# A change to a kernel

A Trainium2 kernel in Tile for eight cores. Each change is traced through the code before it is run; then its result is given, and at the end why.

## The inputs

From the reference program:

~~~python
D_MODEL = 1024
BATCH = 1
SEQ = 512
DEPTH = 2
N_A_LAYERS = DEPTH // 2
N_B_LAYERS = DEPTH - N_A_LAYERS
EPS = 1e-6
GLA_HEADS = 4
GLA_DK = D_MODEL // 2
GLA_DV = D_MODEL
GLA_HK = GLA_DK // GLA_HEADS
GLA_HV = GLA_DV // GLA_HEADS
GLA_GATE_RANK = 16
GLA_GATE_NORM = 16.0
GLA_CHUNK = 64
GLA_IN = 2 * GLA_DK + 2 * GLA_DV + GLA_GATE_RANK
FOX_HD = 64
FOX_HEADS = D_MODEL // FOX_HD
FOX_QBLOCK = 128
FOX_FGATE_BIAS = 2.0
PEER_HEADS = 8
PEER_NKEYS = 128
PEER_EXPERTS = PEER_NKEYS * PEER_NKEYS
PEER_TOPK = 16
PEER_DQ = 256
PEER_TOKBLOCK = 128
kernel_name = "yoco_gla_fox_peer_adaln"
F32 = jnp.float32
_drawn_inputs = setup_float32
def setup_float32(seed: int = 0) -> dict:
    key = jax.random.key(0)
    ks = jax.random.split(key, 21)
    def nrm(k, shape, scale):
        return jax.random.normal(k, shape, F32) * scale
    NA, NB, D = N_A_LAYERS, N_B_LAYERS, D_MODEL
    return {
        'x': nrm(ks[0], (BATCH, SEQ, D), 1.0),
        'c': nrm(ks[1], (BATCH, D), 1.0),
        'mod_w': nrm(ks[2], (DEPTH, D, 6 * D), 0.5 * D ** -0.5),
        'mod_b': nrm(ks[3], (DEPTH, 6 * D), 0.02),
        'gla_w_in': nrm(ks[4], (NA, D, GLA_IN), D ** -0.5),
        'gla_w_gate2': nrm(ks[5], (NA, GLA_GATE_RANK, GLA_DK), GLA_GATE_RANK ** -0.5),
        'gla_b_gate': nrm(ks[6], (NA, GLA_DK), 0.02),
        'gla_o_norm': 1.0 + nrm(ks[7], (NA, GLA_HV), 0.02),
        'gla_w_out': nrm(ks[8], (NA, GLA_DV, D), GLA_DV ** -0.5),
        'kv_mod_w': nrm(ks[9], (D, 2 * D), 0.5 * D ** -0.5),
        'kv_mod_b': nrm(ks[10], (2 * D,), 0.02),
        'fox_w_kvf': nrm(ks[11], (D, 2 * D + FOX_HEADS), D ** -0.5),
        'fox_b_f': FOX_FGATE_BIAS + nrm(ks[12], (FOX_HEADS,), 0.1),
        'fox_k_norm': 1.0 + nrm(ks[13], (FOX_HD,), 0.02),
        'fox_w_qg': nrm(ks[14], (NB, D, 2 * D), D ** -0.5),
        'fox_q_norm': 1.0 + nrm(ks[15], (NB, FOX_HD), 0.02),
        'fox_w_out': nrm(ks[16], (NB, D, D), D ** -0.5),
        'peer_w_q': nrm(ks[17], (DEPTH, D, PEER_HEADS * PEER_DQ), D ** -0.5),
        'peer_sub_keys': nrm(ks[18], (DEPTH, PEER_HEADS, 2, PEER_NKEYS, PEER_DQ // 2), (PEER_DQ // 2) ** -0.5),
        'peer_u': nrm(ks[19], (DEPTH, PEER_EXPERTS, D), D ** -0.5),
        'peer_v': nrm(ks[20], (DEPTH, PEER_EXPERTS, D), PEER_HEADS ** -0.5),
    }
def setup_float32(seed=0):
    import zlib
    import numpy as np
    out = dict(_drawn_inputs(seed))
    spreads = {}
    factors = {'gla_b_gate': 4.718,
     'gla_o_norm': 3.425,
     'kv_mod_b': 5.52,
     'fox_b_f': 49.448,
     'fox_k_norm': 8.0,
     'fox_q_norm': 8.0}
    for name, (base, spread) in spreads.items():
        noise = np.random.default_rng([zlib.crc32(name.encode()), seed]).standard_normal(out[name].shape)
        drawn = base * np.exp(spread * noise) if base else spread * noise
        out[name] = jnp.asarray(drawn.astype(out[name].dtype))
    for name, factor in factors.items():
        out[name] = (out[name] * factor).astype(out[name].dtype)
    return out
def setup_inputs():
    return {k: jnp.asarray(v).astype(jnp.bfloat16) for k, v in setup_float32(0).items()}
~~~

## The kernel

This version passes the check below. Parts that the changes do not touch are left out, as marked.

~~~python
from concourse import mybir
import concourse.bass as bass
import concourse.tile as tile
from concourse.kernels.custom_comms.mesh import (
    tile_mesh_alltoall_device,
    tile_mesh_allgather_device,
    tile_mesh_einops_device,
)
GROUPS = [list(range(8))]
BF = mybir.dt.bfloat16
F32 = mybir.dt.float32
I32 = mybir.dt.int32
A = mybir.AluOpType
AF = mybir.ActivationFunctionType
AX = mybir.AxisListType
EPS = 1e-6
ALL8 = ("core_a", "core_b", "hbm")
TB = 16
NB = 64 // TB
LOGEXP = "natural_log_exp_and_others"
def input_shard_spec():
    return {
        "peer_u": (None, ALL8, None),
        "peer_v": (None, ALL8, None),
# ... lines 25 to 30 left out
    }
def kernel(tc, ins, outs):
    nc = tc.nc
    pid = nc.partition_id()
    V, S, PE, PL = nc.vector, nc.scalar, nc.tensor, nc.gpsimd
    def a2a(o, i, stream=None):
        tile_mesh_alltoall_device(tc, o, i, replica_groups=GROUPS, stream=stream)
    def ag(o, i, stream=None):
        tile_mesh_allgather_device(tc, o, i, "R p f -> S p R f", replica_groups=GROUPS, stream=stream)
# ... lines 40 to 56 stand in the diff
        S.preload_act_table_set(LOGEXP)
        c8 = C.tile([8, 128], BF, name="c8")
# ... lines 59 to 93 stand in the diff
        PL.affine_select(out=ident[:], in_=ident[:], compare_op=A.not_equal, fill=1.0, base=0, pattern=[[-1, 128]], channel_multiplier=1)
        tri = C.tile([128, 128], F32, name="tri")
        PL.memset(tri[:], 1.0)
        PL.affine_select(out=tri[:], in_=tri[:], compare_op=A.is_ge, fill=0.0, base=0, pattern=[[1, 128]], channel_multiplier=-1)
        mneg = C.tile([128, 128], BF, name="mneg")
        PL.memset(mneg[:], 0.0)
        PL.affine_select(out=mneg[:], in_=mneg[:], compare_op=A.is_ge, fill=-1e30, base=0, pattern=[[-1, 128]], channel_multiplier=1)
        ones = C.tile([128, 128], BF, name="ones")
        V.memset(ones[:], 1.0)
        bones = C.tile([128, 128], BF, name="bones")
        V.memset(bones[:], 0.0)
        V.memset(bones[0:64, 0:64], 1.0)
        V.memset(bones[64:128, 64:128], 1.0)
        smask = C.tile([128, 4, 128], BF, name="smask")
        V.memset(smask[:], 1.0)
        V.memset(smask[:, :, 0:1], 0.0)
        epst = C.tile([128, 1], F32, name="epst")
        V.memset(epst[:], EPS)
        iot = C.tile([128, 128, TB], BF, name="iot")
        PL.iota(iot[:], pattern=[[1, 128], [0, TB]], base=0, channel_multiplier=0, allow_small_or_imprecise_dtypes=True)
# ... lines 114 to 123 stand in the diff
        t = tp("tp_c")
        PE.transpose(t[:, 0:8], c8[:], ident[0:8, 0:8])
        cT = C.tile([128, 8], BF, name="cT")
        V.tensor_copy(cT[:], t[:, 0:8])
        t = tp("tp_b")
        PE.transpose(t[:, 0:112], mb[:], ident[0:112, 0:112])
        mbT = C.tile([128, 112], F32, name="mbT")
        V.tensor_copy(mbT[:], t[:, 0:112])
        modv = C.tile([128, 112], F32, name="modv")
        msA = C.tile([128, 2], F32, name="msA")
        mrA = C.tile([128, 8, 2], F32, name="mrA")
        p = mm("mpA")
        for j in range(2):
            for k in range(8):
                PE.matmul(p[:, j:j + 1], mwA[:, k, j * 128:(j + 1) * 128], cT[:, k:k + 1], start=(k == 0), stop=(k == 7))
        V.tensor_copy(msA[:], p[:, 0:2])
        ag(mrA[:], msA[:])
        V.tensor_tensor(modv[:, 0:16], mrA[:].rearrange("p a b -> p (a b)"), mbT[:, 0:16], A.add)
# ... lines 142 to 156 stand in the diff
                    PE.transpose(t[:, kk * 512 + i * 128:kk * 512 + (i + 1) * 128], xs[i][:, k * 128:(k + 1) * 128], ident[:])
            for kk in range(2):
                k = k2 * 2 + kk
                if kk == 0:
                    V.tensor_scalar(hT[:, k, :], t[:, kk * 512:(kk + 1) * 512], modv[:, 8 + k:9 + k], modv[:, k:k + 1], A.mult, A.add)
                else:
                    S.activation(hT[:, k, :], t[:, kk * 512:(kk + 1) * 512], AF.Identity, scale=modv[:, 8 + k:9 + k], bias=modv[:, k:k + 1])
        def proj(name, w, c0, c1, rhs):
            p = mm(name)
            for k in range(8):
                PE.matmul(p[0:c1 - c0, :], w[:, k, c0:c1], rhs(k), start=(k == 0), stop=(k == 7))
            return p
        def proj_tok(name, w, c0, lhs):
            p = mm(name)
            for i in range(4):
                for k in range(8):
                    PE.matmul(p[:, i * 128:(i + 1) * 128], lhs(k, i), w[:, k, c0:c0 + 128], start=(k == 0), stop=(k == 7))
            return p
        rh = lambda k: hT[:, k, :]
        pglow = proj("pglow", gw, 512, 528, rh)
        glow = sc("glow", BF)[0:16]
        V.tensor_copy(glow, pglow[0:16, :])
# ... lines 179 to 184 stand in the diff
            S.activation(az, zb, AF.Abs)
            S.activation(az, az, AF.Exp, scale=-1.0)
            S.activation(az, az, AF.Ln, bias=1.0)
            V.scalar_tensor_tensor(az, zb, 0.0, az, A.min, A.subtract)
            return az
        gk = log_sigmoid(zb, "gk")
        bb = SP.tile([128, 512], F32, name="bb", tag="s")
        V.tensor_tensor_scan(bb[:], smask[:].rearrange("p a b -> p (a b)"), gk, 0.0, A.mult, A.add)
        bq = bb[:].rearrange("p (a b) -> p a b", b=32)
        bc = bb[:].rearrange("p (a b) -> p a b", b=128)
        pk = proj("pk", gw, 128, 256, rh)
        pq = proj("pq", gw, 0, 128, rh)
        I16 = 1.0 / 16
        CL = 640.0
        dq = sc("dq")
        V.tensor_tensor(dq.rearrange("p (a b) -> p a b", b=32), bq, bq[:, :, 15:16].to_broadcast([128, 16, 32]), A.subtract)
        V.tensor_scalar(dq, dq, CL, None, A.min)
        S.activation(dq, dq, AF.Exp, scale=I16)
        qe = sc("qe", BF)
        V.scalar_tensor_tensor(qe, pq[:], 128.0 ** -0.5, dq, A.mult, A.mult)
        eb = sc("eb")
        S.activation(eb, bb[:], AF.Exp, scale=I16)
        qb = sc("qb", BF)
        V.scalar_tensor_tensor(qb, pq[:], 128.0 ** -0.5, eb, A.mult, A.mult)
        dl = sc("dl")
        V.tensor_tensor(dl.rearrange("p (a b) -> p a b", b=128), bc, bc[:, :, 127:128].to_broadcast([128, 4, 128]), A.subtract)
        S.activation(dl, dl, AF.Exp, scale=-I16)
        kd = sc("kd", BF)
        V.tensor_tensor(kd, pk[:], dl, A.mult)
# ... lines 214 to 224 stand in the diff
        pk4 = pk[:].rearrange("p (a b) -> p a b", b=128)
        for i in range(4):
            n = 32 * (i + 1)
            V.tensor_tensor(kh[:, :, OFF[i]:OFF[i] + n], dk[:, :, OFF[i]:OFF[i] + n], pk4[:, :, 0:n], A.mult)
        pv = proj_tok("pv", gw, 256, lambda k, i: hT[:, k, i * 128:(i + 1) * 128])
        vs = sc("vs", BF)
        S.copy(vs, pv[:])
        t = tp("tp_kd")
        for c in range(4):
            PE.transpose(t[:, c * 128:(c + 1) * 128], kd[:, c * 128:(c + 1) * 128], ident[:])
        kdT = sc("kdT", BF)
        V.tensor_copy(kdT, t[:, 0:512])
        pu = mm("pu")
        for c in range(3):
            PE.matmul(pu[:, c * 128:(c + 1) * 128], kdT[:, c * 128:(c + 1) * 128], vs[:, c * 128:(c + 1) * 128], start=True, stop=True)
# ... lines 240 to 242 left out
        S.copy(sb[:, 0:128], pu[:, 0:128])
        for c in range(1, 3):
            o = slice(c * 128, (c + 1) * 128)
            V.scalar_tensor_tensor(st[:, o], st[:, (c - 1) * 128:c * 128], dec[:, c, :], pu[:, o], A.mult, A.add)
            V.tensor_copy(sb[:, o], st[:, o])
        pa = mm("pa")
        for c in range(4):
            for i in range(4):
                n = 32 * (i + 1)
                o = c * 128 + i * 32
                PE.matmul(pa[0:n, o:o + 32], kh[:, c, OFF[i]:OFF[i] + n], qe[:, o:o + 32], start=True, stop=True)
        at = sc("at", BF)
        V.memset(at, 0.0)
        at4 = at.rearrange("p (a b) -> p a b", b=128)
        pa4 = pa[:].rearrange("p (a b) -> p a b", b=128)
        for i in range(4):
            n = 32 * (i + 1)
            V.tensor_tensor(at4[0:n, :, i * 32:i * 32 + 32], pa4[0:n, :, i * 32:i * 32 + 32], tri[0:n, i * 32:i * 32 + 32].unsqueeze(1).to_broadcast([n, 4, 32]), A.mult)
        po = mm("po")
        for c in range(4):
            o = slice(c * 128, (c + 1) * 128)
            PE.matmul(po[:, o], vs[:, o], at[:, o], start=True, stop=(c == 0))
            if c:
                PE.matmul(po[:, o], sb[:, (c - 1) * 128:c * 128], qb[:, o], start=False, stop=True)
        pg = proj("pg", gw, 384, 512, rh)
        def sigmoid(src, name, bias=None):
            s_ = sc(name)
            if bias is None:
                V.tensor_scalar(s_, src, -80.0, None, A.max)
            else:
                V.tensor_scalar(s_, src, bias, -80.0, A.add, A.max)
            S.activation(s_, s_, AF.Exp, scale=-1.0)
            V.tensor_scalar(s_, s_, 1.0, None, A.add)
            V.reciprocal(s_, s_)
            return s_
        sg = sigmoid(pg[:], "sg")
        V.scalar_tensor_tensor(sg, pg[:], vecf[:, 1:2], sg, A.mult, A.mult)
        osq = sc("osq", BF)
# ... lines 281 to 301 stand in the diff
            V.tensor_tensor(modv[:, o:o + n].rearrange("p (a b) -> p a b", b=w_), mrB[:, :, a:a + w_], mbT[:, o:o + n].rearrange("p (a b) -> p a b", b=w_), A.add)
        for o in (32, 56, 80, 104):
# ... lines 304 to 309 stand in the diff
        xT = XR.tile([128, 8, 64], F32, name="xT", tag="x")
# ... lines 311 to 318 stand in the diff
            ldw(wq[:], ins["peer_w_q"][l])
            keys = W.tile([128, 2, 128], BF, name="keys", tag="keys")
            nc.sync.dma_start(out=keys[:], in_=ins["peer_sub_keys"][l, 0].rearrange("h n d -> n h d"))
            t = tp("tp_k")
            for h in range(2):
                PE.transpose(t[:, h * 128:(h + 1) * 128], keys[:, h, :], ident[:])
# ... lines 325 to 346 stand in the diff
                for r in range(8):
                    PE.matmul(p[:, k * 64:(k + 1) * 64], wo[:, r, k * 128:(k + 1) * 128], rhs(r), start=(r == 0), stop=(r == 7))
            xn = XR.tile([128, 8, 64], F32, name=name, tag="x")
            V.tensor_tensor(xn[:], p[:].rearrange("p (a b) -> p a b", b=64), mod(g_off), A.mult)
            V.tensor_tensor(xn[:], xn[:], xin[:], A.add)
            return xn
        def rms(xn, name):
            sq = sc("sq" + name, BF)
            S.activation(sq, xn[:].rearrange("p a b -> p (a b)"), AF.Square)
            p = mm("pr" + name)
            for k in range(8):
                PE.matmul(p[:, 0:64], ones[:], sq[:, k * 64:(k + 1) * 64], start=(k == 0), stop=(k == 7))
            r = D.tile([128, 64], F32, name="rstd", tag="rstd")
            S.activation(r[:], p[:, 0:64], AF.Ln, bias=epst[:], scale=1.0 / 1024)
            S.activation(r[:], r[:], AF.Exp, scale=-0.5)
# ... lines 362 to 369 stand in the diff
        S.activation(ghs[:], ghs[:], AF.Ln, bias=epst[:], scale=1.0 / 256)
        S.activation(ghs[:], ghs[:], AF.Exp, scale=-0.5)
        ogn = C.tile([128, 8, 64], BF, name="ogn")
        V.tensor_tensor(
            ogn[:].rearrange("p (h two) t -> p h two t", two=2),
# ... lines 375 to 381 stand in the diff
            V.tensor_tensor(h3, xin[:], rb, A.mult)
            V.tensor_tensor(h3, h3, mod(sc_o), A.mult)
            h2 = D.tile([128, 512], BF, name="h2", tag="h2")
            V.tensor_tensor(h2[:].rearrange("p (a b) -> p a b", b=64), h3, mod(sh_o), A.add)
            ha = W.tile([128, 8, 512], BF, name="ha", tag="hT")
            ag(ha[:], h2[:])
# ... lines 388 to 394 stand in the diff
                if s == 0:
                    S.copy(q, p[:])
# ... lines 397 to 402 stand in the diff
                for i in range(4):
                    PE.matmul(p[:, i * 128:(i + 1) * 128], qs[s][:, i * 128:(i + 1) * 128], kT[:, s, :], start=True, stop=True)
                sx = sc("sx")
                V.scalar_tensor_tensor(sx.bitcast(I32).rearrange("p (a b) -> p a b", b=128), p[:].bitcast(I32).rearrange("p (a b) -> p a b", b=128), -128, ioti[:].unsqueeze(1).to_broadcast([128, 4, 128]), A.bitwise_and, A.bitwise_or)
                sy = sc("sy")
                for i in range(4):
                    sl = slice(i * 128, (i + 1) * 128)
                    V.max(VC[s][:, 0, i, 0:8], sx[:, sl])
                    V.match_replace(sy[:, sl], VC[s][:, 0, i, 0:8], sx[:, sl], -3e38)
# ... lines 412 to 414 left out
                V.tensor_scalar(VC[s][:, 1].rearrange("p a b -> p (a b)"), ci[:], 128.0 if s == 0 else 1.0, None, A.mult)
# ... lines 416 to 420 left out
            for (a0, na, nb) in ((0, 1, 16), (1, 1, 8), (2, 2, 5), (4, 4, 3), (8, 8, 1)):
                o = cd[:, :, off:off + na * nb].rearrange("p g (a b) -> p g a b", b=nb)
                V.tensor_tensor(o, v0_[:, :, a0:a0 + na].unsqueeze(3).to_broadcast([128, 8, na, nb]),
                                v1_[:, :, 0:nb].unsqueeze(2).to_broadcast([128, 8, na, nb]), A.add)
# ... lines 425 to 438 left out
            V.tensor_tensor(td[:], tv[:], tv[:, :, 0:1].to_broadcast([128, 4, 16]), A.subtract)
            S.activation(td[:], td[:], AF.Exp)
# ... lines 441 to 444 left out
            V.tensor_copy(trip[:, :, 0:2, :].rearrange("p i c k -> p c i k"), ii[:])
            zs = C.tile([128, 4], F32, name="zs", tag="zs")
            V.tensor_reduce(zs[:], td[:], axis=AX.X, op=A.add)
            V.reciprocal(zs[:], zs[:])
            V.tensor_tensor(trip[:, :, 2, :], td[:], zs[:].unsqueeze(2).to_broadcast([128, 4, 16]), A.mult)
            t = tp("tp_r")
            for i in range(4):
                PE.transpose(t[0:48, i * 128:(i + 1) * 128], trip[:, i].rearrange("p c k -> p (c k)"), ident[:])
            tT = C.tile([48, 512], BF, name="tT", tag="tT")
# ... lines 454 to 459 stand in the diff
                Pm = Q.tile([128, 128, TB], BF, name="Pm", tag="q")
                Qm = Q.tile([128, 128, TB], BF, name="Qm", tag="q")
                def bc3(c):
                    return rt[:, c, bs].unsqueeze(1).to_broadcast([128, 128, TB])
                V.tensor_tensor(Pm[:], iot[:], bc3(0), A.is_equal)
                V.tensor_tensor(Pm[:], Pm[:], bc3(2), A.mult)
                V.tensor_tensor(Qm[:], iot[:], bc3(1), A.is_equal)
                Gs = Q.tile([128, 8, 16, TB], BF, name="Gs", tag="q")
                for q in range(TB // 4):
                    p = mm("pG")
                    for j in range(4):
                        tt = q * 4 + j
# ... lines 472 to 501 stand in the diff
                            PE.matmul(p[:, kk * 128:(kk + 1) * 128], v[:, il, k * 128:(k + 1) * 128], Wb[:, il, :], start=(il == 0), stop=(il == 15))
                    S.copy(ys[:, :, hf * 4:hf * 4 + 4, :].rearrange("p s k t -> p k s t"), p[:].rearrange("p (k s t) -> p k s t", k=4, s=8))
                yr = D.tile([128, 8, 8 * TB], BF, name="yr", tag="yr")
                a2a(yr[:], ys[:].rearrange("p s k t -> p s (k t)"), stream="y")
                yf = D.tile([128, 8, TB], F32, name="yf", tag="yf")
                V.tensor_reduce(yf[:], yr[:].rearrange("p r (k t) -> p k t r", t=TB), axis=AX.X, op=A.add)
# ... lines 508 to 544 stand in the diff
        V.tensor_scalar(zf, pf[0:2, :], fb2[:], None, A.add)
        lf = log_sigmoid(zf, "lf", 2)
        one2 = sc("one2")[0:2]
        V.memset(one2, 1.0)
        cum = sc("cum")[0:2]
        V.tensor_tensor_scan(cum, one2, lf, 0.0, A.mult, A.add)
        cparts = []
        for j in range(3):
            cb = C.tile([2, 512], BF, name=f"cb{j}")
# ... lines 554 to 556 left out
            cparts.append(cb)
        def qk(name, c0, c1, bias, gain):
            p = proj("p" + name, fs, c0, c1, rh2)
            f = sc("f" + name)
            V.tensor_scalar(f, p[:], bias, None, A.add)
            sq = sc("q" + name, BF)
            S.activation(sq, f, AF.Square)
            ps = mm("ps" + name)
            PE.matmul(ps[:], bones[:], sq, start=True, stop=True)
            r = sc("r" + name)
            S.activation(r, ps[:], AF.Ln, bias=epst[:], scale=1.0 / 64)
            S.activation(r, r, AF.Exp, scale=-0.5)
            o = sc("o" + name, BF)
            V.scalar_tensor_tensor(o, f, gain, r, A.mult, A.mult)
            return o
        kn = qk("kn", 0, 128, fb[:, 0:1], vecf[:, 2:3])
        qn = qk("qn", 258, 386, fb[:, 1:2], vecf[:, 3:4])
        pv = proj("pvf", fs, 128, 256, rh2)
        vT = sc("vT", BF)
        V.tensor_scalar(vT, pv[:], fb[:, 3:4], None, A.add)
        t = tp("tp_v")
        for i in range(4):
            PE.transpose(t[:, i * 128:(i + 1) * 128], vT[:, i * 128:(i + 1) * 128], ident[:])
        vf = sc("vf", BF)
        V.tensor_copy(vf, t[:, 0:512])
# ... lines 582 to 610 stand in the diff
        fm = D.tile([128, 8, 64], BF, name="fm", tag="h2")
# ... lines 612 to 629 stand in the diff
~~~

## The check

Each version is built for the chip and then run in the instruction-level simulator with its race detector on. The run must end, and the outputs must be finite and agree with the reference within bounds. A version can fail by a data race, a semaphore race, a deadlock, NaN or inf, wrong values, a read of memory that it has not written, or a refusal by the build. The simulator fills memory that was never written with NaN and refuses most reads of bytes that still belong to an earlier tile. Tile gives a tile its slot at its first write; tiles of one tag take their slots in the order in which the code first writes them, while other ready work may be reordered; a deadlock over slots is found when the kernel is built. The race detector takes semaphore waits and drains, with what follows from them, as order. Queue order serves between TensorE's matmuls and transposes, except in the row-tile case below; on another engine it does not order a compute instruction's write after an earlier compute instruction's read, whatever the distance. It also counts as data races, when nothing orders them, two engines on one PSUM bank and 32-partition quadrant, reads included; two matmuls from different row tiles of one tiling mode into one bank and quadrant; and two Pool instructions in which different Q7 cores both read or both write the same 16 partitions, the cores being counted from each operand's start partition. A wait on an engine's compute instruction covers its earlier compute instructions. Most reads of SBUF or PSUM bytes last written under another tensor's name are refused, padding included.

## Change 1, to the kernel above

~~~diff
--- before.py
+++ after.py
@@ -40,17 +40,29 @@
     with (
         tc.sbuf_pool(name="c", bufs=1) as C,
         tc.sbuf_pool(name="w", bufs=1) as W,
-        tc.sbuf_pool(name="s", bufs=10) as SP,
+        tc.sbuf_pool(name="s", bufs=9) as SP,
         tc.sbuf_pool(name="d", bufs=2) as D,
-        tc.sbuf_pool(name="q", bufs=8) as Q,
+        tc.sbuf_pool(name="q", bufs=6) as Q,
+        tc.sbuf_pool(name="u", bufs=4) as UP,
         tc.sbuf_pool(name="r", bufs=3) as XR,
-        tc.psum_pool(name="mm", bufs=6) as PM,
-        tc.psum_pool(name="tp", bufs=2) as PT,
+        tc.psum_pool(name="mm", bufs=3) as PM,
+        tc.psum_pool(name="pa", bufs=2) as PA,
+        tc.psum_pool(name="tp", bufs=1) as PT,
+        tc.psum_pool(name="tu", bufs=2) as PU,
     ):
         def mm(name):
             return PM.tile([128, 512], F32, name=name, tag="mm")
+        def ma(name):
+            return PA.tile([128, 512], F32, name=name, tag="pa")
+        tph = PT.tile([128, 2, 512], BF, name="tph")
+        tpn = [0]
         def tp(name):
-            return PT.tile([128, 1024], BF, name=name, tag="tp")
+            tpn[0] ^= 1
+            return tph[:, tpn[0]]
+        def tu(name):
+            return PU.tile([128, 1024], BF, name=name, tag="tu")
+        def gate(dma, on):
+            tc.add_manual_dep(dma.ins, on.ins.name, mybir.DependencyInfo(mybir.DependencyClass.Sync, mybir.DependencyReason.DATA), reason="gate")
         def sc(name, dt=F32):
             t = SP.tile([128, 512], F32, name=name, tag="s")
             return t[:] if dt == F32 else t[:].bitcast(dt)[:, 0:512]
@@ -59,35 +71,42 @@
         nc.sync.dma_start(out=c8[:], in_=ins["c"][0].rearrange("(k p) -> k p", p=128))
         mwA = Q.tile([128, 8, 256], BF, name="mwA", tag="q")
         nc.sync.dma_start(out=mwA[:], in_=ins["mod_w"][0][:, bass.ds(pid * 256, 256)].rearrange("(k p) c -> p k c", p=128))
-        mb = C.tile([112, 128], BF, name="mb")
-        nc.sync.dma_start(out=mb[0:48, :], in_=ins["mod_b"][0].rearrange("(j p) -> j p", p=128))
-        nc.sync.dma_start(out=mb[48:96, :], in_=ins["mod_b"][1].rearrange("(j p) -> j p", p=128))
-        nc.sync.dma_start(out=mb[96:112, :], in_=ins["kv_mod_b"].rearrange("(j p) -> j p", p=128))
         xs = []
         for i in range(4):
             x = Q.tile([128, 1024], BF, name="x", tag="q")
             nc.sync.dma_start(out=x[:], in_=ins["x"][0, i * 128:(i + 1) * 128, :])
             xs.append(x)
+        mb = C.tile([112, 128], BF, name="mb")
+        nc.scalar.dma_start(out=mb[0:48, :], in_=ins["mod_b"][0].rearrange("(j p) -> j p", p=128))
+        nc.scalar.dma_start(out=mb[48:96, :], in_=ins["mod_b"][1].rearrange("(j p) -> j p", p=128))
+        nc.scalar.dma_start(out=mb[96:112, :], in_=ins["kv_mod_b"].rearrange("(j p) -> j p", p=128))
         wi = ins["gla_w_in"][0]
         gw = W.tile([128, 8, 528], BF, name="gw", tag="pw")
         def ldw(dst, src):
-            nc.sync.dma_start(out=dst, in_=src.rearrange("(k p) c -> p k c", p=128))
+            return nc.sync.dma_start(out=dst, in_=src.rearrange("(k p) c -> p k c", p=128))
         ldw(gw[:, :, 512:528], wi[:, 3072:3088])
         ldw(gw[:, :, 128:256], wi[:, bass.ds((pid // 2) * 128 + 512, 128)])
         ldw(gw[:, :, 0:128], wi[:, bass.ds((pid // 2) * 128, 128)])
-        ldw(gw[:, :, 256:384], wi[:, bass.ds(pid * 128 + 1024, 128)])
-        ldw(gw[:, :, 384:512], wi[:, bass.ds(pid * 128 + 2048, 128)])
         wg2 = C.tile([16, 128], BF, name="wg2")
         nc.sync.dma_start(out=wg2[:], in_=ins["gla_w_gate2"][0])
         vecs = C.tile([128, 4], BF, name="vecs")
         nc.sync.dma_start(out=vecs[:, 0:1], in_=ins["gla_b_gate"].rearrange("a p -> p a"))
         nc.sync.dma_start(out=vecs[:, 1:2], in_=ins["gla_o_norm"].rearrange("a p -> p a"))
+        ldw(gw[:, :, 256:384], wi[:, bass.ds(pid * 128 + 1024, 128)])
+        ldw(gw[:, :, 384:512], wi[:, bass.ds(pid * 128 + 2048, 128)])
+        mwB = []
+        for (l, o) in ((0, 2048), (0, 2304), (1, 0), (1, 256), (1, 512), (2, 0)):
+            w = Q.tile([128, 8, 256], BF, name="mwB", tag="q")
+            n = (512, 768, 256)[l]
+            src = ins["kv_mod_w"] if l == 2 else ins["mod_w"][l]
+            ldw(w[:], src[:, bass.ds(pid * n + o, 256)])
+            mwB.append(w)
         for h in range(2):
             nc.sync.dma_start(out=vecs[h * 64:h * 64 + 64, 2:3], in_=ins["fox_k_norm"].rearrange("(p a) -> p a", a=1))
             nc.sync.dma_start(out=vecs[h * 64:h * 64 + 64, 3:4], in_=ins["fox_q_norm"].rearrange("a p -> p a"))
         bf2 = C.tile([2, 1], BF, name="bf2")
         nc.sync.dma_start(out=bf2[:], in_=ins["fox_b_f"].rearrange("(p a) -> p a", a=1))
-        xo = Q.tile([64, 1024], BF, name="xo", tag="q")
+        xo = XR.tile([64, 1024], BF, name="xo", tag="x")
         nc.sync.dma_start(out=xo[:], in_=ins["x"][0, bass.ds(pid * 64, 64), :])
         ident = C.tile([128, 128], BF, name="ident")
         PL.memset(ident[:], 0.0)
@@ -114,10 +133,6 @@
         ioti = C.tile([128, 128], I32, name="ioti")
         PL.iota(ioti[:], pattern=[[1, 128]], base=0, channel_multiplier=0)
         vecf = C.tile([128, 4], F32, name="vecf")
-        V.tensor_copy(vecf[:], vecs[:])
-        V.tensor_scalar(vecf[:, 3:4], vecf[:, 3:4], 0.125, None, A.mult)
-        bff = C.tile([2, 1], F32, name="bff")
-        V.tensor_copy(bff[:], bf2[:])
         sel = C.tile([2, 2, 128], BF, name="sel")
         for h in range(2):
             V.tensor_scalar(sel[:, h, :], ident[0:2, h:h + 1].to_broadcast([2, 128]), -1.0, None, A.mult)
@@ -142,15 +157,18 @@
         V.tensor_scalar(modv[:, 8:16], modv[:, 8:16], 1.0, None, A.add)
         ssq = C.tile([128, 4], F32, name="ssq")
         for i in range(4):
-            junk = Q.tile([128, 1024], BF, name="junk", tag="q")
-            S.activation(junk[:], xs[i][:], AF.Square, accum_out=ssq[:, i:i + 1])
+            junk = SP.tile([128, 512], F32, name="junk", tag="s")[:].bitcast(BF)
+            if i % 2 == 0:
+                S.activation(junk, xs[i][:], AF.Square, accum_out=ssq[:, i:i + 1])
+            else:
+                V.scalar_tensor_tensor(junk, xs[i][:], 1.0, xs[i][:], A.mult, A.mult, accum_out=ssq[:, i:i + 1])
         S.activation(ssq[:], ssq[:], AF.Ln, bias=epst[:], scale=1.0 / 1024)
         S.activation(ssq[:], ssq[:], AF.Exp, scale=-0.5)
         for i in range(4):
             V.tensor_scalar(xs[i][:], xs[i][:], ssq[:, i:i + 1], None, A.mult)
         hT = W.tile([128, 8, 512], BF, name="hT", tag="hT")
         for k2 in range(4):
-            t = tp("tp_h")
+            t = tu("tp_h")
             for kk in range(2):
                 k = k2 * 2 + kk
                 for i in range(4):
@@ -179,6 +197,7 @@
         pz = mm("pz")
         PE.matmul(pz[:], wg2[:], glow, start=True, stop=True)
         zb = sc("zb")
+        V.tensor_copy(vecf[:, 0:2], vecs[:, 0:2])
         V.tensor_scalar(zb, pz[:], vecf[:, 0:1], None, A.add)
         def log_sigmoid(zb, name, np_=128):
             az = sc(name + "a")[0:np_]
@@ -214,11 +233,12 @@
         dec = C.tile([128, 4, 1], F32, name="dec")
         S.activation(dec[:], bc[:, :, 127:128], AF.Exp, scale=I16)
         OFF = [0, 32, 96, 192]
-        dk = W.tile([128, 4, 320], F32, name="dk", tag="Ag")
+        scr = W.tile([128, 8192], F32, name="scr", tag="v")
+        dk = scr[:, 0:1280].rearrange("p (a b) -> p a b", b=320)
         for i in range(4):
             n = 32 * (i + 1)
             V.tensor_tensor(dk[:, :, OFF[i]:OFF[i] + n], bc[:, :, 0:n], bc[:, :, 32 * i + 15:32 * i + 16].to_broadcast([128, 4, n]), A.subtract)
-        dkf = dk[:].rearrange("p a b -> p (a b)")
+        dkf = scr[:, 0:1280]
         V.tensor_scalar(dkf, dkf, -CL, None, A.max)
         S.activation(dkf, dkf, AF.Exp, scale=-I16)
         kh = W.tile([128, 4, 320], BF, name="kh")
@@ -281,21 +301,17 @@
         S.activation(osq, po[:], AF.Square)
         pss = mm("pss")
         PE.matmul(pss[:], ones[:], osq, start=True, stop=True)
-        gm = Q.tile([128, 8, 96], F32, name="gm", tag="q")
+        gm = scr[:, 1280:2048].rearrange("p (a b) -> p a b", b=96)
         V.tensor_tensor(gm[:, :, 0:32].bitcast(BF), po[:].rearrange("p (s t) -> p s t", t=64), sg.rearrange("p (s t) -> p s t", t=64), A.mult)
         S.copy(gm[:, :, 32:96], pss[:].rearrange("p (s t) -> p s t", t=64))
-        gr = Q.tile([128, 8, 96], F32, name="gr", tag="q")
-        a2a(gr[:], gm[:])
-        mwB = W.tile([128, 8, 1536], BF, name="mwB", tag="v")
-        ldw(mwB[:, :, 0:512], ins["mod_w"][0][:, bass.ds(pid * 512 + 2048, 512)])
-        ldw(mwB[:, :, 512:1280], ins["mod_w"][1][:, bass.ds(pid * 768, 768)])
-        ldw(mwB[:, :, 1280:1536], ins["kv_mod_w"][:, bass.ds(pid * 256, 256)])
+        gr = scr[:, 2048:2816].rearrange("p (a b) -> p a b", b=96)
+        a2a(gr, gm)
         msB = C.tile([128, 12], F32, name="msB")
         mrB = C.tile([128, 8, 12], F32, name="mrB")
-        p = mm("mpB")
+        p = ma("mpB")
         for j in range(12):
             for k in range(8):
-                PE.matmul(p[:, j:j + 1], mwB[:, k, j * 128:(j + 1) * 128], cT[:, k:k + 1], start=(k == 0), stop=(k == 7))
+                PE.matmul(p[:, j:j + 1], mwB[j // 2][:, k, j % 2 * 128:j % 2 * 128 + 128], cT[:, k:k + 1], start=(k == 0), stop=(k == 7))
         V.tensor_copy(msB[:], p[:, 0:12])
         ag(mrB[:], msB[:], stream="mods")
         for (o, n, a, w_) in ((16, 32, 0, 4), (48, 48, 4, 6), (96, 16, 10, 2)):
@@ -304,6 +320,10 @@
             V.tensor_scalar(modv[:, o:o + 8], modv[:, o:o + 8], 1.0, None, A.add)
         def mod(o):
             return modv[:, o:o + 8].unsqueeze(2).to_broadcast([128, 8, 64])
+        V.tensor_copy(vecf[:, 2:4], vecs[:, 2:4])
+        V.tensor_scalar(vecf[:, 3:4], vecf[:, 3:4], 0.125, None, A.mult)
+        bff = C.tile([2, 1], F32, name="bff")
+        V.tensor_copy(bff[:], bf2[:])
         t = tp("tp_x")
         for k in range(8):
             PE.transpose(t[:, k * 64:(k + 1) * 64], xo[:, k * 128:(k + 1) * 128], ident[0:64, 0:64])
@@ -311,8 +331,8 @@
         V.tensor_copy(xT[:], t[:, 0:512].rearrange("p (a b) -> p a b", b=64))
         def load_wo(src):
             w = W.tile([128, 8, 1024], BF, name="wo", tag="Ag")
-            for i in range(2):
-                nc.sync.dma_start(out=w[:, 4 * i:4 * i + 4, :], in_=src[512 * i:512 * (i + 1)].rearrange("(k p) c -> p k c", p=128))
+            for i in range(4):
+                nc.sync.dma_start(out=w[:, 2 * i:2 * i + 2, :], in_=src[256 * i:256 * (i + 1)].rearrange("(k p) c -> p k c", p=128))
             return w
         def load_route(l):
             wq = W.tile([128, 8, 256], BF, name="wq", tag="wq")
@@ -325,22 +345,32 @@
             kT = W.tile([128, 2, 128], BF, name="keysT", tag="keysT")
             V.tensor_copy(kT[:], t[:, 0:256].rearrange("p (a b) -> p a b", b=128))
             return wq, kT
-        def load_u(l):
-            uT = W.tile([128, 16, 8, 128], BF, name="uT", tag="uT")
+        def load_us(l):
+            res = []
             for q in range(8):
-                us = Q.tile([128, 2, 1024], BF, name="us", tag="q")
+                us = UP.tile([128, 2, 1024], BF, name="us", tag="us")
                 nc.sync.dma_start(out=us[:], in_=ins["peer_u"][l, q * 256:(q + 1) * 256].rearrange("(k p) d -> p k d", p=128))
+                res.append(us)
+            return res
+        def new_uT():
+            return W.tile([128, 16, 8, 128], BF, name="uT", tag="uT")
+        def trans_u(uT, uss, qs_):
+            for q in qs_:
                 for j in range(2):
-                    t = tp("tp_u")
+                    t = tu("tp_u")
                     for k in range(8):
-                        PE.transpose(t[:, k * 128:(k + 1) * 128], us[:, j, k * 128:(k + 1) * 128], ident[:])
-                    V.tensor_copy(uT[:, q * 2 + j].rearrange("p a b -> p (a b)"), t[:])
-            return uT
-        def load_v(l):
+                        PE.transpose(t[:, k * 128:(k + 1) * 128], uss[q][:, j, k * 128:(k + 1) * 128], ident[:])
+                    dst = uT[:, q * 2 + j].rearrange("p a b -> p (a b)")
+                    if j == 0:
+                        V.tensor_copy(dst, t[:])
+                    else:
+                        S.copy(dst, t[:])
+        def load_v(l, gates):
             v = W.tile([128, 16, 1024], BF, name="v", tag="v")
-            for q in range(4):
-                nc.sync.dma_start(out=v[:, q * 4:(q + 1) * 4, :], in_=ins["peer_v"][l, q * 512:(q + 1) * 512].rearrange("(k p) d -> p k d", p=128))
-            return v
+            def step(q):
+                d = nc.sync.dma_start(out=v[:, q * 2:(q + 1) * 2, :], in_=ins["peer_v"][l, q * 256:(q + 1) * 256].rearrange("(k p) d -> p k d", p=128))
+                return d
+            return v, step
         def out_proj(wo, rhs, g_off, xin, name):
             p = mm("p_" + name)
             for k in range(8):
@@ -362,8 +392,9 @@
             return r[:].unsqueeze(1).to_broadcast([128, 8, 64])
         wo0 = load_wo(ins["gla_w_out"][0])
         rt0 = load_route(0)
-        uT0 = load_u(0)
-        v0 = load_v(0)
+        us0 = load_us(0)
+        uT0 = new_uT()
+        trans_u(uT0, us0, range(8))
         grs = gr[:, :, 32:96].rearrange("p (h two) t -> p h two t", two=2)
         ghs = C.tile([128, 4, 64], F32, name="ghs")
         V.tensor_tensor(ghs[:], grs[:, :, 0, :], grs[:, :, 1, :], A.add)
@@ -375,7 +406,7 @@
             gr[:, :, 0:32].bitcast(BF).rearrange("p (h two) t -> p h two t", two=2),
             ghs[:].unsqueeze(2).to_broadcast([128, 4, 2, 64]), A.mult)
         x1 = out_proj(wo0, lambda r: ogn[:, r, :], 16, xT, "x1")
-        def peer(l, xin, wq, kT, uT, v, sh_o, sc_o, g_o, name):
+        def peer(l, xin, wq, kT, uT, vl, sh_o, sc_o, g_o, name, after_u, blk):
             rb = rms(xin, name)
             h2f = sc("h2f" + name)
             h3 = h2f.rearrange("p (a b) -> p a b", b=64)
@@ -388,7 +419,7 @@
             hk = ha[:].rearrange("p r (k t) -> p k r t", t=64)
             qs = []
             for s in range(2):
-                p = mm("pqr")
+                p = ma("pqr")
                 for k in range(8):
                     PE.matmul(p[:], wq[:, k, s * 128:(s + 1) * 128], hk[:, k], start=(k == 0), stop=(k == 7))
                 q = sc("qr", BF)
@@ -397,6 +428,16 @@
                 else:
                     V.tensor_copy(q, p[:])
                 qs.append(q)
+            Ag = W.tile([128, 16, 512], BF, name="Ag", tag="Ag")
+            v, vstep = vl
+            def u_phase():
+                for il in range(16):
+                    p = ma("pA")
+                    for k in range(8):
+                        PE.matmul(p[:], uT[:, il, k, :], hk[:, k], start=(k == 0), stop=(k == 7))
+                    g_ = S.activation(Ag[:, il, :], p[:], AF.Gelu)
+                    if vstep and il % 2 == 0:
+                        gate(vstep(il // 2), g_)
             VC = [C.tile([128, 2, 4, 16], F32, name=f"VC{s}", tag=f"VC{s}") for s in range(2)]
             for s in range(2):
                 p = mm("psr")
@@ -454,6 +495,9 @@
             V.tensor_copy(tT[:], t[0:48, 0:512])
             rt = D.tile([128, 3, 64], BF, name="rt", tag="rt")
             tile_mesh_einops_device(tc, rt[:], tT[:], rearrange="R (c k) (S t) -> S (R k) c t", sizes=dict(c=3, t=64), replica_groups=GROUPS)
+            u_phase()
+            S.preload_act_table_set(LOGEXP)
+            after_u()
             Gr = []
             for b in range(NB):
                 bs = slice(b * TB, (b + 1) * TB)
@@ -472,30 +516,22 @@
                         PE.matmul(p[:, j * 128:(j + 1) * 128], Qm[:, :, tt], Pm[:, :, tt], start=True, stop=True)
                     src = p[:].rearrange("p (t s i) -> p t s i", t=4, s=8)
                     dst = Gs[:, :, :, q * 4:q * 4 + 4].rearrange("p s i t -> p t s i")
-                    if q % 2:
-                        S.copy(dst, src)
-                    else:
-                        V.tensor_copy(dst, src)
+                    S.copy(dst, src)
                 g = D.tile([128, 8, 16 * TB], BF, name="Gr", tag="Gr")
                 a2a(g[:], Gs[:].rearrange("p s i t -> p s (i t)"), stream="g")
                 Gr.append(g)
-            Ag = W.tile([128, 16, 512], BF, name="Ag", tag="Ag")
-            for il in range(16):
-                p = mm("pA")
-                for k in range(8):
-                    PE.matmul(p[:], uT[:, il, k, :], hk[:, k], start=(k == 0), stop=(k == 7))
-                S.activation(Ag[:, il, :], p[:], AF.Gelu)
-            S.preload_act_table_set(LOGEXP)
             xn = XR.tile([128, 8, 64], F32, name="x_" + name, tag="x")
             for b in range(NB):
                 Wb = Q.tile([128, 16, 8 * TB], BF, name="Wb", tag="q")
-                V.tensor_tensor(
-                    Wb[:].rearrange("p i (r t) -> p i r t", t=TB),
-                    Gr[b][:].rearrange("p r (i t) -> p i r t", t=TB),
-                    Ag[:].rearrange("p i (r b t) -> p i b r t", r=8, t=TB)[:, :, b], A.mult)
+                for i4 in range(4):
+                    il4 = slice(i4 * 4, i4 * 4 + 4)
+                    V.tensor_tensor(
+                        Wb[:, il4].rearrange("p i (r t) -> p i r t", t=TB),
+                        Gr[b][:].rearrange("p r (i t) -> p i r t", t=TB)[:, il4],
+                        Ag[:].rearrange("p i (r b t) -> p i b r t", r=8, t=TB)[:, il4, b], A.mult)
                 ys = D.tile([128, 8, 8, TB], BF, name="ys", tag="ys")
                 for hf in range(2):
-                    p = mm("pY")
+                    p = ma("pY")
                     for kk in range(4):
                         k = hf * 4 + kk
                         for il in range(16):
@@ -508,37 +544,56 @@
                 bs = slice(b * TB, (b + 1) * TB)
                 V.tensor_tensor(yf[:], yf[:], mod(g_o)[:, :, 0:TB], A.mult)
                 V.tensor_tensor(xn[:, :, bs], yf[:], xin[:, :, bs], A.add)
+                blk(b, xn)
             return xn
-        x2 = peer(0, x1, rt0[0], rt0[1], uT0, v0, 24, 32, 40, "p0")
+        kvf = ins["fox_w_kvf"]
         fw = W.tile([128, 8, 514], BF, name="fw", tag="pw")
-        kvf = ins["fox_w_kvf"]
-        ldw(fw[:, :, 0:128], kvf[:, bass.ds(pid * 128, 128)])
-        ldw(fw[:, :, 128:256], kvf[:, bass.ds(pid * 128 + 1024, 128)])
-        ldw(fw[:, :, 256:258], kvf[:, bass.ds(pid * 2 + 2048, 2)])
-        ldw(fw[:, :, 258:386], ins["fox_w_qg"][0][:, bass.ds(pid * 128, 128)])
-        ldw(fw[:, :, 386:514], ins["fox_w_qg"][0][:, bass.ds(pid * 128 + 1024, 128)])
-        wo1 = load_wo(ins["fox_w_out"][0])
+        fb = C.tile([128, 4], F32, name="fb")
+        fb2 = C.tile([2, 1], F32, name="fb2")
         shv = C.tile([128, 2, 8], BF, name="shv")
-        V.tensor_copy(shv[:, 0, :], modv[:, 96:104])
-        V.tensor_copy(shv[:, 1, :], modv[:, 48:56])
-        p = mm("pfb")
-        for (c0, c1, o, m) in ((0, 128, 0, 0), (258, 386, 1, 1), (386, 514, 2, 1), (128, 256, 3, 0), (256, 258, 4, 0)):
-            for k in range(8):
-                PE.matmul(p[0:c1 - c0, o:o + 1], fw[:, k, c0:c1], shv[:, m, k:k + 1], start=(k == 0), stop=(k == 7))
+        hold = {}
+        def fox_weights():
+            ldw(fw[:, :, 0:128], kvf[:, bass.ds(pid * 128, 128)])
+            ldw(fw[:, :, 128:256], kvf[:, bass.ds(pid * 128 + 1024, 128)])
+            ldw(fw[:, :, 256:258], kvf[:, bass.ds(pid * 2 + 2048, 2)])
+            ldw(fw[:, :, 258:386], ins["fox_w_qg"][0][:, bass.ds(pid * 128, 128)])
+            ldw(fw[:, :, 386:514], ins["fox_w_qg"][0][:, bass.ds(pid * 128 + 1024, 128)])
+            V.tensor_copy(shv[:, 0, :], modv[:, 96:104])
+            V.tensor_copy(shv[:, 1, :], modv[:, 48:56])
+            p = mm("pfb")
+            for (c0, c1, o, m) in ((0, 128, 0, 0), (258, 386, 1, 1), (386, 514, 2, 1), (128, 256, 3, 0), (256, 258, 4, 0)):
+                for k in range(8):
+                    PE.matmul(p[0:c1 - c0, o:o + 1], fw[:, k, c0:c1], shv[:, m, k:k + 1], start=(k == 0), stop=(k == 7))
+            for k in range(8):
+                PL.tensor_scalar(fw[:, k, 0:258], fw[:, k, 0:258], modv[:, 104 + k:105 + k], None, A.mult)
+                PL.tensor_scalar(fw[:, k, 258:514], fw[:, k, 258:514], modv[:, 56 + k:57 + k], None, A.mult)
+            V.tensor_copy(fb[:], p[:, 0:4])
+            V.tensor_tensor(fb2[:], p[0:2, 4:5], bff[:], A.add)
+        xa = {}
+        def fox_blk(b, xc):
+            if b == 0:
+                xa["t"] = W.tile([128, 4, 8, 128], BF, name="xa", tag="hT")
+            if b == NB - 1:
+                hold["us1"] = load_us(1)
+                hold["wo1"] = load_wo(ins["fox_w_out"][0])
+                hold["rt1"] = load_route(1)
+            bs = slice(b * TB, (b + 1) * TB)
+            sq = D.tile([128, 8, TB], BF, name="sqb", tag="sqb")
+            S.activation(sq[:], xc[:, :, bs], AF.Square)
+            p = mm("prb")
+            for k in range(8):
+                PE.matmul(p[:, 0:TB], ones[:], sq[:, k, :], start=(k == 0), stop=(k == 7))
+            r = D.tile([128, TB], F32, name="rstdb", tag="rstdb")
+            S.activation(r[:], p[:, 0:TB], AF.Ln, bias=epst[:], scale=1.0 / 1024)
+            S.activation(r[:], r[:], AF.Exp, scale=-0.5)
+            xn = D.tile([128, 8, TB], BF, name="xnb", tag="xnb")
+            V.tensor_tensor(xn[:], xc[:, :, bs], r[:].unsqueeze(1).to_broadcast([128, 8, TB]), A.mult)
+            ag(xa["t"][:].rearrange("p b r f -> p r b f")[:, :, b], xn[:].rearrange("p k t -> p (k t)"), stream="x")
+        x2 = peer(0, x1, rt0[0], rt0[1], uT0, load_v(0, True), 24, 32, 40, "p0", fox_weights, fox_blk)
+        wo1 = hold["wo1"]
+        rt1 = hold["rt1"]
         fs = fw
-        for k in range(8):
-            V.tensor_scalar(fs[:, k, 0:258], fw[:, k, 0:258], modv[:, 104 + k:105 + k], None, A.mult)
-            V.tensor_scalar(fs[:, k, 258:514], fw[:, k, 258:514], modv[:, 56 + k:57 + k], None, A.mult)
-        fb = C.tile([128, 4], F32, name="fb")
-        V.tensor_copy(fb[:], p[:, 0:4])
-        fb2 = C.tile([2, 1], F32, name="fb2")
-        V.tensor_tensor(fb2[:], p[0:2, 4:5], bff[:], A.add)
-        rb = rms(x2, "f")
-        xn = D.tile([128, 512], BF, name="xn", tag="h2")
-        V.tensor_tensor(xn[:].rearrange("p (a b) -> p a b", b=64), x2[:], rb, A.mult)
-        xa = W.tile([128, 8, 512], BF, name="xa", tag="hT")
-        ag(xa[:], xn[:])
-        xk = xa[:].rearrange("p r (k t) -> p k r t", t=64)
+        xk = xa["t"][:].rearrange("p b r (k t) -> p k r b t", t=TB)
         rh2 = lambda k: xk[:, k]
         pf = proj("pf", fs, 256, 258, rh2)
         zf = sc("zf")[0:2]
@@ -582,29 +637,33 @@
         pgf = proj("pgf", fs, 386, 514, rh2)
         sgf = sigmoid(pgf[:], "sgf", fb[:, 2:3])
         osb = sc("osb", BF)
-        for i in range(4):
+        smx = C.tile([128, 8], F32, name="smx")
+        ssm = C.tile([128, 8], F32, name="ssm")
+        pof = PA.tile([128, 8, 64], F32, name="pof", tag="pa")
+        n_ = 0
+        for i in (3, 2, 1, 0):
             n = (i + 1) * 128
-            pof = mm("pof")
             for h in range(2):
+                j8 = i * 2 + h
                 hs = slice(h * 64, (h + 1) * 64)
                 p = mm("psc")
+                n_ += 1
                 PE.matmul(p[:, 0:n], qn[hs, i * 128:n], kn[hs, 0:n], start=True, stop=False)
                 for j in range(3):
                     PE.matmul(p[:, 0:n], sel[:, h, :], cparts[j][:, 0:n], start=False, stop=False)
                 PE.matmul(p[:, i * 128:n], ident[:], mneg[:], start=False, stop=True)
-                st2 = D.tile([128, 2], F32, name="st2", tag="st2")
-                V.tensor_reduce(st2[:, 0:1], p[:, 0:n], axis=AX.X, op=A.max, negate=True)
+                V.tensor_reduce(smx[:, j8:j8 + 1], p[:, 0:n], axis=AX.X, op=A.max, negate=True)
                 pe = sc("pe", BF)
-                S.activation(pe[:, 0:n], p[:, 0:n], AF.Exp, bias=st2[:, 0:1], accum_out=st2[:, 1:2])
+                S.activation(pe[:, 0:n], p[:, 0:n], AF.Exp, bias=smx[:, j8:j8 + 1], accum_out=ssm[:, j8:j8 + 1])
                 t = tp("tp_p")
                 for j in range(i + 1):
                     PE.transpose(t[:, j * 128:(j + 1) * 128], pe[:, j * 128:(j + 1) * 128], ident[:])
                 pT = sc("pT", BF)
                 V.tensor_copy(pT[:, 0:n], t[:, 0:n])
                 for j in range(i + 1):
-                    PE.matmul(pof[:, h * 64:(h + 1) * 64], pT[:, j * 128:(j + 1) * 128], vf[:, j * 128 + h * 64:j * 128 + h * 64 + 64], start=(j == 0), stop=(j == i))
-                V.reciprocal(st2[:, 1:2], st2[:, 1:2])
-                V.tensor_scalar(osb[:, i * 128 + h * 64:i * 128 + h * 64 + 64], pof[:, h * 64:(h + 1) * 64], st2[:, 1:2], None, A.mult)
+                    PE.matmul(pof[:, j8, :], pT[:, j * 128:(j + 1) * 128], vf[:, j * 128 + h * 64:j * 128 + h * 64 + 64], start=(j == 0), stop=(j == i))
+        V.reciprocal(ssm[:], ssm[:])
+        V.tensor_tensor(osb.rearrange("p (a b) -> p a b", b=64), pof[:], ssm[:].unsqueeze(2).to_broadcast([128, 8, 64]), A.mult)
         t = tp("tp_o")
         for i in range(4):
             PE.transpose(t[:, i * 128:(i + 1) * 128], osb[:, i * 128:(i + 1) * 128], ident[:])
@@ -612,18 +671,25 @@
         V.tensor_tensor(fm[:].rearrange("p a b -> p (a b)"), t[:, 0:512], sgf, A.mult)
         fr = C.tile([128, 8, 64], BF, name="fr")
         a2a(fr[:], fm[:])
-        rt1 = load_route(1)
-        uT1 = load_u(1)
-        v1 = load_v(1)
+        uT1 = new_uT()
+        trans_u(uT1, hold["us1"], range(8))
+        v1 = load_v(1, True)
+        for q in range(8):
+            v1[1](q)
         x3 = out_proj(wo1, lambda r: fr[:, r, :], 64, x2, "x3")
-        x4 = peer(1, x3, rt1[0], rt1[1], uT1, v1, 72, 80, 88, "p1")
-        xb = D.tile([128, 512], BF, name="xb", tag="h2")
-        V.tensor_copy(xb[:], x4[:].rearrange("p a b -> p (a b)"))
-        t = tp("tp_f")
-        for k in range(8):
-            PE.transpose(t[0:64, k * 128:(k + 1) * 128], xb[:, k * 64:(k + 1) * 64], ident[:])
-        xw = Q.tile([64, 1024], BF, name="xw", tag="q")
-        V.tensor_copy(xw[:], t[0:64, :])
-        xf = W.tile([64, 8, 1024], BF, name="xf", tag="Ag")
-        ag(xf[:], xw[:])
-        nc.sync.dma_start(out=outs[0][0].rearrange("(r t) d -> t r d", t=64), in_=xf[:])
+        of = {}
+        def out_blk(b, xc):
+            bs = slice(b * TB, (b + 1) * TB)
+            xb = D.tile([128, 8, TB], BF, name="xb", tag="xnb")
+            V.tensor_copy(xb[:], xc[:, :, bs])
+            t = tu("tp_f")
+            for k in range(8):
+                PE.transpose(t[0:TB, k * 128:(k + 1) * 128], xb[:, k, :], ident[:])
+            xw = Q.tile([TB, 1024], BF, name="xw", tag="q")
+            S.copy(xw[:], t[0:TB, :])
+            if b == 0:
+                of["t"] = W.tile([TB, 2, 8, 1024], BF, name="xf", tag="uT")
+            xfb = of["t"][:, b % 2]
+            ag(xfb, xw[:], stream="x")
+            nc.sync.dma_start(out=outs[0][0].rearrange("(r b t) d -> t b r d", r=8, t=TB)[:, b], in_=xfb)
+        peer(1, x3, rt1[0], rt1[1], uT1, (v1[0], None), 72, 80, 88, "p1", lambda: None, out_blk)
~~~

### Trace

1. The diff by hunk.
 - Pools: `s` 10→9, `q` 8→6, new `u` (4); PSUM becomes `mm` 3, `pa` 2, `tp` 1, `tu` 2. `tp()` alternates halves of one tile `tph`; `gate` adds a manual edge.
 - Loads: `mb` moves to the ACT queue, `mwB` becomes six `q` tiles, `xo` goes to tag `x`.
 - `vecf`/`bff` copies move later. `junk` moves to tag `s`, with two of the squares on VectorE.
 - `dk`, `gm`, `gr` become views of `scr`, tag `v`.
 - `load_u` splits into `load_us`/`trans_u`; `load_v` returns a `step`.
 - `peer`: `u_phase` comes before the G blocks, with `after_u` and `blk` callbacks; `Wb` is built in four parts.
 - Fox: weights are scaled on Pool, and the normalised x is gathered per block into `xa`.
 - Attention: one `pof` bank, with `smx`/`ssm` columns.
 - Output: per-block transpose, gather and store.

2. PSUM space. 3+2+1+2 = 8 banks. `tph` is 2·512·2 B = 2 KiB, one bank; `tu` is 1024·2 B, one bank; `pof` is 8·64·4 B, one bank. This is exactly the eight banks of the Trainium skill's PSUM page.

3. `return tph[:, tpn[0]]`. Could PE write half 1 while VectorE reads half 0 of the same bank? That would be a collision. Both halves belong to one tensor, and Tile serializes two engines on one bank within a tensor, so a semaphore stands between them. Widths: 8, 112, 512, 256 and 512 columns all fit in 512; the 1024-wide users (`tp_h`, `tp_u`, `tp_f`) moved to `tu`. Inputs with K of 8, 64, 112 and 128 all start at partition 0, so no second row tile enters the bank.

4. `mm` with 3 slots. First writes run …pk, pq, pv, pu, pa, po, pg, pss. pk is held until `kh`, and pq until `qb`; neither needs a later `mm` tile. po stays until `gm`, which needs `sg` and so pg; pss is the third. po+pg+pss = 3, so no cycle. In the G loop, pG is released by `S.copy`.

5. `s` with 9 slots. In the first mixer, around `at`, qe, qb, vs, kdT, `at` and the state tiles make about seven. In attention, kn, qn, vf and sgf stay, plus pe/pT in turn; `osb` is now first written after the loop. Nine suffices in the printed code.

6. `q` with 6 slots. mwA, four x and mwB0 fill it; mwB1 waits for mwA's matmuls and the rest for the `tp_h` transposes. No x reader waits on mwB. In `peer`, `Gr` has 2 buffers and four blocks: the all-to-all of block 2 waits for `Wb0` to read Gr0, and `Wb0` comes after Pm3, Qm3 and Gs3. Held at that point: Gs2 and Gs3. Pm/Qm are freed by the pG matmuls. Wb0 takes a free slot and releases Gr0.

7. `load_us` writes eight tiles over 4 slots. us4 waits for `trans_u` on q=0, which needs only us0, `ident`, a `tu` bank and uT. For layer 1, uT1 needs uT0 released, and its last reader is `u_phase` of layer 0. The later wo1 and route loads may be ordered ahead. No cycle.

8. Shared W tags. `v`: scr (32 KiB), v0 (32 KiB), v1. v0's first write waits for the last scr reader, `ogn`; nothing in `ogn` waits for v. `Ag`: wo0, Ag, wo1, Ag; wo1 is requested in `fox_blk(3)`, after Wb3's reads. `hT`: hT, ha, xa, ha; xa is first written in block 0, after `u_phase` read ha. `uT`: xf is [16,2,8,1024] bf16 = 32 KiB, after `u_phase` of layer 1. All are in order.

9. `gate(vstep(il // 2), g_)`: il = 0, 2, …, 14 issue steps 0 to 7, each two 1024-wide rows; together 16 rows. With the edge in either direction no cycle arises, since the loads need no Gelu result and the Gelu none of v. Layer 1 passes `None` after issuing q = 0..7.

10. `a2a(gr, gm)` uses two ranges of scr: 1280–2048 and 2048–2816, against dk at 0–1280. Disjoint, and fully written: columns 0:32 by VectorE, 32:96 by ScalarE.

11. `V.scalar_tensor_tensor(junk, …, accum_out=ssq…)`: bf16 inputs in the same quadrant, junk 512 fp32 words seen as 1024 bf16, fp32 accumulator. The Trainium skill does not say which fold this accumulator uses; a sum is the expected one. The later `Ln` is gated on it by tile tracking.

12. `vecf` columns 0:2 are written before `zb` and `sg`; 2:4 before `qk`. `bff` is written before `fox_weights`. No unwritten read.

13. `PL.tensor_scalar(fw…)`: SBUF only, as Pool needs, since it cannot access PSUM. The pfb matmuls read unscaled fw first, and tracking orders the in-place write after them. All operands start at partition 0, so each core keeps its own 16 partitions.

14. `xk` is "p b r (k t) -> p k r b t": token r·64+b·16+t, 8·4·16 = 512 columns, three free dims. For b = 0, 1, 2 and 3 the gather fills `xa[:, b, r, :]`, so every element is written before the projections.

15. `pof` groups. Group (3,0) issues four matmuls, `start` on j = 0. `start` clears the bank's written bits, not its data. Can another group's start fall between? All four depend on the same `pT` copy, and the next group comes later in code order; finished columns keep their values. `ssm` holds sums per j8, and `osb` column i·128+h·64 matches j8 = 2i+h.

16. `out_blk`: `[:, b % 2]` is reused at b = 2 after the store of b = 0, same tile, tracked. "(r b t) d -> t b r d" puts rows at r·64+b·16+t, which is right.

17. SBUF space in bytes. W: 8448+8192+32768+2560+16384+32768+4096+512+512 = 106240. Q 24576, UP 16384, SP 18432, XR 6144, D about 21888. Printed C tiles are about 18528. Sum about 212192 against about 208 KiB. The declarations of `ci`, `cd`, `tv`, `td`, `ii` and `trip` are left out, so whether they fit cannot be settled. The old total was about 7296 lower. Since 208 KiB is itself given as approximate, this remains the open risk.

18. Weighing. No ordering fault, cycle or index fault was found. The riskiest new access is PE writing one `tph` half beside a VectorE read of the other, closed by `tph` being one tensor. The remaining doubts are SBUF space, refused at build if exceeded, and then the accumulator in step 11. The printed lines alone fit, so the forecast is a pass with reserve.

Verdict before the run: it passes the check (chance of passing: 57 in 100).

### Result

The version was refused by the build.

~~~text
ValueError: Not enough space for pool "r" with 6 kb per partition, max_allocated=0 in MemoryType.SB. There was 0.78125 kb per partition left
Pool allocated at kernel.py:55
~~~

## Trying a fix

Step 17 left this open: pool "r" needs 6 KiB, 0.78125 KiB remains, so 5344 bytes are missing. A repair must supply them. `kh` (2560 bytes) fits in idle `scr` words; the new pool `u` can give one 4096-byte slot and still prefetch three tiles.

~~~diff
--- before.py
+++ after.py
@@ -44,5 +44,5 @@
         tc.sbuf_pool(name="d", bufs=2) as D,
         tc.sbuf_pool(name="q", bufs=6) as Q,
-        tc.sbuf_pool(name="u", bufs=4) as UP,
+        tc.sbuf_pool(name="u", bufs=3) as UP,
         tc.sbuf_pool(name="r", bufs=3) as XR,
         tc.psum_pool(name="mm", bufs=3) as PM,
@@ -242,5 +242,5 @@
         V.tensor_scalar(dkf, dkf, -CL, None, A.max)
         S.activation(dkf, dkf, AF.Exp, scale=-I16)
-        kh = W.tile([128, 4, 320], BF, name="kh")
+        kh = scr[:, 2816:3456].bitcast(BF).rearrange("p (a b) -> p a b", b=320)
         pk4 = pk[:].rearrange("p (a b) -> p a b", b=128)
         for i in range(4):
~~~

The two edits free 6656 bytes against 5344 missing, which leaves 1312, and "r" is the last SBUF pool. `kh` takes words 2816 to 3455 of `scr`, beyond `gr`, and its matmuls run before v0 needs the slot. With three slots us3 waits for the transposes of us0, the same chain as us4 before. The build stopped before scheduling, so a slot deadlock or a race elsewhere may still show; a pass is somewhat more likely than not. Chance of passing: 56 in 100.

The patched version deadlocked.

~~~text
concourse.bass_interp.DeadlockException: Deadlock detected!
Tile Gr_3067 (needed by I-3069, InstRemoteDMABroadcastHostgenTriggerAnt from custom_comms/mesh.py::135) is waiting for a slot of tag 'Gr' (without tag= or offset=, a tile's tag is its name) of pool 'd' (bufs=2); all of that tag's slots are held by Gr_2993, Gr_3030.
If the tiles on a line above must be live at the same time, raise bufs= for their tag or give some of them another tag.
Core 0, ins I-3072, InstRemoteDMABroadcastHostgenTriggerAnt from custom_comms/mesh.py::144 deadlocked waiting for instruction I-3069, InstRemoteDMABroadcastHostgenTriggerAnt from custom_comms/mesh.py::135 to complete in instruction I-3072
Core 0, ins I-3073, InstRemoteWaitInc from custom_comms/mesh.py::156 deadlocked waiting for instruction I-3072, InstRemoteDMABroadcastHostgenTriggerAnt from custom_comms/mesh.py::144 to complete in instruction I-3073
[cut]
~~~

### A second try, on top of the first

The first fault is gone: the pools fit, and a deadlock that it hid shows. Gr_3067 waits for a slot of tag 'Gr', held by Gr_2993 and Gr_3030, and I-3072 and I-3073 wait on its trigger I-3069. Ids 37 apart match three successive G blocks, so the third needs the first `Gr` back. Only `Wb` reads free one, and `Wb0` comes behind `Pm`, `Qm` and `Gs` of block 3 in tag "q", which the change cut to 6. The message is cut before it shows what holds `Wb0`, so that link is only likely. A repair can let four `Gr` live at once. Tag "us" has slots of the same 4096 bytes, idle from `trans_u` until `load_us(1)`; five of them cost what `Gr` and three did.

~~~diff
--- before.py
+++ after.py
@@ -44,5 +44,5 @@
         tc.sbuf_pool(name="d", bufs=2) as D,
         tc.sbuf_pool(name="q", bufs=6) as Q,
-        tc.sbuf_pool(name="u", bufs=3) as UP,
+        tc.sbuf_pool(name="u", bufs=5) as UP,
         tc.sbuf_pool(name="r", bufs=3) as XR,
         tc.psum_pool(name="mm", bufs=3) as PM,
@@ -518,5 +518,5 @@
                     dst = Gs[:, :, :, q * 4:q * 4 + 4].rearrange("p s i t -> p t s i")
                     S.copy(dst, src)
-                g = D.tile([128, 8, 16 * TB], BF, name="Gr", tag="Gr")
+                g = UP.tile([128, 8, 16 * TB], BF, name="Gr", tag="us")
                 a2a(g[:], Gs[:].rearrange("p s i t -> p s (i t)"), stream="g")
                 Gr.append(g)
~~~

Space is unchanged: 8192 bytes leave "d" and 8192 join "u". Five slots hold all four `Gr`, so no all-to-all of a G block waits for a `Wb`. First writes run us0, four `Gr`, us1, four `Gr`; us1 is loaded in `fox_blk(3)`, after the last `Wb` read, and each us is freed by its transposes. If `Wb0` is held by something else, the deadlock returns, and races in the new per-block gathers are still untested. Chance of passing: 50 in 100.

The patched version passed the check.

The build now accepts the version and the check passes; it was not run on a chip. The patch cures the space fault. For the deadlock no run tested `Gr` alone: the first try had also cut "u" to three slots, the last raised it to five, and that `Wb0` was held behind tag "q" stays a guess. It gives up the separate slots: us1 tiles now wait for `Gr` releases, and the `Gr` of each layer for that layer's `trans_u`.

## Why change 1 failed

The build ran out of SBUF. A pool has to fit in what is left per partition, a rule that the message itself gives. The change grew the pools by 7296 B: `UP` added 16384, the new `D` tags a net 1088, `smx` and `ssm` 64, while "s" returned 2048 and "q" 8192. The passing kernel therefore had 7296 − 5344 = 1952 B spare, and that protected it. Pool "r" did not change its size; it is the one at which space ended.

The second fault, a deadlock over slots, showed in the version of the first try. Its rule comes from the check: a tile waits for a slot of its tag, tiles of one tag are first written in code order, and a circle of such waits is found when the kernel is built. The runs show a deadlock with three `us` slots and two `Gr` slots, and none with five shared ones. The message is cut before its circle closes, and the runs do not show which of the two counts mattered.

On a chip. The build refuses this version, so no program exists and nothing reaches a chip.

The trace in hindsight. The false step is 18, on the point that step 17 left open. The sums of step 17 recount correctly (212192 B printed, a limit of about 208 KiB, about 600 B to spare), but step 18 let "The printed lines alone fit" carry it to a pass, treating the tiles whose declarations were left out as if they needed little.

Their printed uses give lower bounds. `trip[:, i]` has 48 columns for each of four i, 384 B at 2 bytes; `ii[:]` holds 128 elements, 256 B; `tv`, `td` and `ci` hold 64 each, 128 B apiece at 2 bytes. That is 1024 B, above about 600, unless they share slots, and `cd` comes on top. With about 208 KiB as the limit, the message puts the unprinted share at about 6,000 B.

Step 17 noted growth of 7296 B without asking whether a passing kernel this full could have had that much spare.

The deadlock does not show step 7 false. It argued for four `us` slots, and the deadlock came with three; a version with four `us` slots and two `Gr` slots never got past the space check. The patched version passed with both counts changed, so it does not test the chain of step 7 either.

To carry over. When a change grows the SBUF pools or tiles of a kernel near the 208 KiB limit, add up the growth in bytes, and bound tiles with unseen declarations from below by their printed slices before calling the total a fit. Such a bound can rule a fit out, but cannot prove one. When slots are then cut to make it fit, trace the slot waits again with the new counts.
